# A change to a kernel

A Trainium2 kernel in Tile for eight cores. Each change is traced through the code before it is run; then its result is given, and at the end why.

## The inputs

From the reference program:

~~~python
D_MODEL = 1024
BATCH = 1
SEQ = 4096
DEPTH = 1
HEAD_DIM = 64
MIX_WIDTH = D_MODEL
ATTN_WIDTH = MIX_WIDTH // 2
ATTN_Q_HEADS = ATTN_WIDTH // HEAD_DIM
ATTN_KV_HEADS = 2
KV_WIDTH = ATTN_KV_HEADS * HEAD_DIM
WINDOW = 128
ATTN_BLOCK = 128
RWKV_WIDTH = MIX_WIDTH // 4
RWKV_HEADS = RWKV_WIDTH // HEAD_DIM
DECAY_LORA = 64
ICLR_LORA = 64
RWKV_LN_EPS = 64e-5
GLA_VAL_WIDTH = MIX_WIDTH // 4
GLA_HEADS = 4
GLA_VAL_DIM = GLA_VAL_WIDTH // GLA_HEADS
GLA_KEY_WIDTH = GLA_VAL_WIDTH // 2
GLA_KEY_DIM = GLA_KEY_WIDTH // GLA_HEADS
GLA_GATE_LORA = 16
GLA_GATE_NORMALIZER = 16.0
GLA_CHUNK = 64
IN_SPLITS = (ATTN_WIDTH, KV_WIDTH, KV_WIDTH, ATTN_WIDTH,
             3 * RWKV_WIDTH, RWKV_WIDTH,
             GLA_KEY_WIDTH, GLA_KEY_WIDTH, GLA_VAL_WIDTH, GLA_VAL_WIDTH)
IN_WIDTH = 2 * ATTN_WIDTH + 2 * KV_WIDTH + 4 * RWKV_WIDTH + 2 * GLA_KEY_WIDTH + 2 * GLA_VAL_WIDTH
NORM_EPS = 1e-6
kernel_name = "hybrid_swa_rwkv7_gla_parallel_heads"
~~~

The reference program's inputs, by name, type and shape, before any split over the cores:

~~~text
x: bfloat16 [1, 4096, 1024]
c: bfloat16 [1, 1024]
ada_w: bfloat16 [1, 1024, 3072]
ada_b: bfloat16 [1, 3072]
norm_pre: bfloat16 [1, 1024]
norm_post: bfloat16 [1, 1024]
w_in: bfloat16 [1, 1024, 3072]
w_out: bfloat16 [1, 1024, 1024]
attn_sinks: bfloat16 [1, 8]
rwkv_mu_rkv: bfloat16 [1, 768]
rwkv_mu_w: bfloat16 [1, 1024]
rwkv_mu_a: bfloat16 [1, 1024]
rwkv_w0: bfloat16 [1, 256]
rwkv_w1: bfloat16 [1, 1024, 64]
rwkv_w2: bfloat16 [1, 64, 256]
rwkv_a0: bfloat16 [1, 256]
rwkv_a1: bfloat16 [1, 1024, 64]
rwkv_a2: bfloat16 [1, 64, 256]
rwkv_k_k: bfloat16 [1, 256]
rwkv_k_a: bfloat16 [1, 256]
rwkv_r_k: bfloat16 [1, 4, 64]
rwkv_ln_w: bfloat16 [1, 256]
rwkv_ln_b: bfloat16 [1, 256]
gla_gk1: bfloat16 [1, 1024, 16]
gla_gk2: bfloat16 [1, 16, 128]
gla_gk_b: bfloat16 [1, 128]
gla_norm_w: bfloat16 [1, 64]
~~~

## The kernel

This version passes the check below. Parts that the changes do not touch are left out, as marked.

~~~python
import numpy as np
import ml_dtypes
from concourse import mybir, bass
from concourse.libnrt import (
    PhysicalAddress,
    get_dma_mask_from_physical,
    logical_to_physical_core_id,
)
BF = mybir.dt.bfloat16
F32 = mybir.dt.float32
U16 = mybir.dt.uint16
A = mybir.AluOpType
AF = mybir.ActivationFunctionType
AX = mybir.AxisListType
GROUPS = [list(range(8))]
ALL = ("core_a", "core_b", "hbm")
NP_BF = ml_dtypes.bfloat16
def input_shard_spec():
    return {"ada_w": (None, None, ALL), "ada_b": (None, ALL)}
def _constants():
    t = np.arange(128)
    ident = np.eye(128)
# ... lines 23 to 35 left out
        ident=ident,
# ... lines 37 to 72 left out
def _per_core():
    tab = np.zeros((8, 128, 12), np.float32)
    for c in range(8):
        tab[c, :, 0] = 1.0 if c > 0 else 0.0
        for j in range(1, 8):
            tab[c, :, j] = 1.0 if j == c else 0.0
    return tab
def kernel(tc, ins, outs, dbg=None):
# ... lines 81 to 92 left out
    V, S, P, PE = nc.vector, nc.scalar, nc.gpsimd, nc.tensor
# ... lines 94 to 98 left out
    ):
        S.preload_act_table_set("natural_log_exp_and_others")
        rot = [0]
        def bank(tag):
            if tag == "pB":
                rot[0] ^= 1
                tag = f"t{rot[0]}"
            return gr.tile([128, 512], F32, name=tag, tag=tag, bufs=2 if tag == "pA" else 1)
        def pair(p):
            if p == 2:
                return bank("t0"), bank("t1")
            if p == 3:
                return bank("pA"), bank("pA")
            return bank(f"w{p}a"), bank(f"w{p}b")
        def after(later, earlier):
            tc.add_manual_dep(later.ins, earlier.ins.name, mybir.DependencyInfo(mybir.DependencyClass.NoSync, mybir.DependencyReason.DATA), reason="table order")
# ... lines 115 to 118 left out
        def sb(shape, dt, name, pool=ap):
            return pool.tile(shape, dt, name=name, tag=share.get(name, name))
        rows_a = sb([19, 128], BF, "rows_a")
        S.dma_start(out=rows_a[0:8, :], in_=ins["c"][0].rearrange("(r p) -> r p", p=128))
        S.dma_start(out=rows_a[8:16, :], in_=ins["norm_pre"][0].rearrange("(r p) -> r p", p=128))
        S.dma_start(out=rows_a[16:19, :], in_=ins["ada_b"][0].rearrange("(r p) -> r p", p=128))
        cst = sb([128, cst_np.shape[1]], BF, "cst")
        def C(name):
            o, n = offs[name]
            return cst[:, o : o + n]
        arena = sb([128, 29696], BF, "arena", wp)
        W = {}
# ... lines 131 to 134 left out
        def win(k, col, n):
            for (lo, hi), t in W.items():
                if lo <= col and col + n <= hi:
                    return t[:, k, col - lo : col - lo + n]
# ... lines 139 to 141 left out
        TK = w_out_f[:, 0:4096].rearrange("p (a i n) -> p a i n", a=2, i=4)
        X = w_out_f[:, 4096:6144].rearrange("p (a i e n) -> p a i e n", a=2, i=4, e=2)
        GS = arena[:, 24576:28672].rearrange("p (a i n) -> p a i n", a=2, i=4)
# ... lines 145 to 151 left out
        xall_f = xall[:].rearrange("p r n -> p (r n)")
# ... lines 153 to 183 left out
        def load_w(lo, hi, eng):
            for (a, b), t in W.items():
                if a <= lo and hi <= b:
                    return eng.dma_start(out=t[:, :, lo - a : hi - a], in_=w_src[:, :, lo:hi])
# ... lines 188 to 193 left out
        Z = sb([128, 2, 8, 4, 64], BF, "Z")
# ... lines 195 to 209 left out
        ps = bank("pB")[:].bitcast(BF)
# ... lines 211 to 219 left out
        ps = bank("pB")
# ... lines 221 to 226 left out
        Q = nc.sync
        gate_dma = Q.dma_start(out=gk1[:], in_=ins["gla_gk1"][0].rearrange("(k p) n -> p k n", p=128))
        tc.add_manual_dep(gate_dma.ins, mine_inst.ins.name, mybir.DependencyInfo(mybir.DependencyClass.Sync, mybir.DependencyReason.DATA), reason="weights behind the broadcast")
        def load(*a_, **k_):
            d = Q.dma_start(*a_, **k_)
            after(d, gate_dma)
# ... lines 233 to 254 left out
        ps = bank("pB")[:].bitcast(BF)
# ... lines 256 to 258 left out
        def par(nm, j=0):
            o, n = rb[nm]
            return pvb[:, o + j : o + j + 1]
        def parn(nm):
            o, n = rb[nm]
            return pvb[:, o : o + n]
        with tc.collective(replica_groups=GROUPS, shared_outs=[ada_all[:]], sems=1) as cc:
            inc = cc.remote_dma_broadcast_einops(ada_all[:], ada_mine[:], remote_sem=cc.sems[0], repeat="R p f -> S p R f")
            cc.wait_inc(cc.sems[0], inc, acquire=[ada_all[:]])
        for u, nm in enumerate(("rwkv_mu_w", "rwkv_mu_a")):
            o, n = rb[nm]
            sl = slice(64 * u, 64 * u + 64)
            P.tensor_tensor(lora_s[:, :, sl], lora1[:, :, sl], pvb[:, o : o + n].unsqueeze(2).to_broadcast([128, 8, 64]), A.mult)
            P.tensor_tensor(lora1[:, :, sl], lora1[:, :, sl], lora_s[:, :, sl], A.subtract)
        lora_m = lora1
        ada = ada_all[:].rearrange("p r f -> p (r f)")
        mod = sb([128, 8], F32, "mod")
        V.scalar_tensor_tensor(mod[:], ada[:, 8:16], 1.0, pva[:, 8:16], A.add, A.mult)
        ssx = sb([128, 5], F32, "ssx")
        rsx = sb([128, 5], F32, "rsx")
# ... lines 279 to 281 left out
        for lo, hi in ((0, 2), (2, 5)):
            for i in range(lo, hi):
                src = xt[:, i, :] if i < 4 else xh
                if i % 2 == 0:
                    S.activation(xn[:, i, :], src, AF.Square, accum_out=ssx[:, i : i + 1])
                else:
                    after(V.tensor_tensor_reduce(xn[:, i, :], src, src, 1.0, 0.0, A.mult, A.add, ssx[:, i : i + 1]), mine_inst)
            S.activation(rsx[:, lo:hi], ssx[:, lo:hi], AF.Ln, scale=1.0 / 1024, bias=eps6[:])
            S.activation(rsx[:, lo:hi], rsx[:, lo:hi], AF.Exp, scale=-0.5)
            for i in range(lo, hi):
                src = xt[:, i, :] if i < 4 else xh
                V.tensor_scalar_mul(xn[:, i, :], src, rsx[:, i : i + 1])
        tbanks = [bank("pA"), bank("pA"), bank("pB"), bank("pB"), *pair(0), *pair(1)]
        for k in range(8):
            ps = tbanks[k][:, :].bitcast(BF)
            for i in range(5):
                o = 0 if i == 4 else 128 + 128 * i
                PE.transpose(ps[:, o : o + 128], xn[:, i, 128 * k : 128 * k + 128], C("ident"))
            if k % 2 == 0:
                V.tensor_scalar(hT[:, k, :], ps[:, 0:640], mod[:, k : k + 1], ada[:, k : k + 1], A.mult, A.add)
            else:
                S.activation(hT[:, k, :], ps[:, 0:640], AF.Identity, scale=mod[:, k : k + 1], bias=ada[:, k : k + 1])
        V.tensor_scalar_mul(hT[:, :, 127:128], hT[:, :, 127:128], tab[:, 0:1])
        ps = bank("pB")[:].bitcast(BF)
        PE.transpose(ps[:, 0:NR2], rows_c[:], C("ident")[0:NR2, 0:NR2])
        V.tensor_copy(pvb[:, NR1 : NR1 + NR2], ps[:, 0:NR2])
        omu = sb([128, 6], F32, "omu")
        V.tensor_scalar(omu[:], parn("rwkv_mu_rkv"), -1.0, 1.0, A.mult, A.add)
        hw0 = sb([128, 4], F32, "hw0")
        V.tensor_scalar_mul(hw0[:, 0:2], parn("rwkv_w0"), 0.5)
        V.tensor_scalar_mul(hw0[:, 2:4], parn("rwkv_a0"), 0.5)
        nkk = sb([128, 2], F32, "nkk")
        V.tensor_scalar_mul(nkk[:], parn("rwkv_k_k"), -1.0)
        hkk = sb([128, 2], F32, "hkk")
        V.tensor_scalar_mul(hkk[:], parn("rwkv_k_k"), 0.5)
        hka = sb([128, 4], F32, "hka")
        V.tensor_scalar_mul(hka[:, 0:2], parn("rwkv_k_a"), 0.5)
        V.tensor_scalar(hka[:, 2:4], parn("rwkv_k_a"), -0.5, 1.0, A.mult, A.add)
        hln = sb([128, 5], F32, "hln")
        V.tensor_scalar_mul(hln[:, 0:2], parn("rwkv_ln_w"), 1.0)
        V.tensor_scalar_mul(hln[:, 2:4], parn("rwkv_ln_b"), 1.0)
        V.tensor_scalar_mul(hln[:, 4:5], parn("gla_norm_w"), 1.0)
        ngkb = sb([128, 1], F32, "ngkb")
        V.tensor_scalar_mul(ngkb[:], parn("gla_gk_b"), -1.0)
        def project(col, n=128, rhs_lo=128, rhs_n=512):
            ps = bank("pA")
            for k in range(8):
                PE.matmul(ps[0:n, 0:rhs_n], win(k, col, n), hT[:, k, rhs_lo : rhs_lo + rhs_n], start=k == 0, stop=k == 7)
            return ps
        lastnle = []
        tanhs = []
        def tanh(o, i_, **kw):
            t = S.activation(o, i_, AF.Tanh, **kw)
            for l_ in lastnle:
                after(t, l_)
            tanhs.append(t)
        def shift_mix(j, o):
            col = 1280 + 128 * j
            ps = project(col)
            hp = bank("w1a")
            for k in range(8):
                PE.matmul(hp[:, 0:1], win(k, col, 128), hT[:, k, 127:128], start=k == 0, stop=k == 7)
            t1 = wk.tile([128, 514], BF, name="t1", tag="t1")
            mu = par("rwkv_mu_rkv", j)
            S.activation(t1[:, 2:514], ps[:], AF.Copy, scale=mu)
            S.activation(t1[:, 1:2], hp[:, 0:1], AF.Copy, scale=mu)
            V.scalar_tensor_tensor(o, ps[:], omu[:, j : j + 1], t1[:, 1:513], A.mult, A.add)
            return o
        rrk = sb([128, 4, 512], BF, "rrk")
# ... lines 351 to 353 left out
        kk2 = sb([128, 2], F32, "kk2")
        V.tensor_mul(kk2[:], parn("rwkv_k_k"), parn("rwkv_k_k"))
        b15 = sb([128, 2], F32, "b15")
        V.memset(b15[:, 0:1], 15.0 * float(np.log(2.0)))
        V.memset(b15[:, 1:2], 2.0**-62)
        alpha = []
        def key(p):
# ... lines 361 to 363 left out
            sq = wk.tile([128, 512], BF, name="sq", tag="bA", bufs=3)
            P.tensor_tensor(sq[:], kraw[p], kraw[p], A.mult)
            ps = bank("w1b")
            PE.matmul(ps[:], blk2[:, p, :], sq[:], start=True, stop=True)
            ssk = wk.tile([128, 512], F32, name="ssk", tag="fA")
# ... lines 369 to 371 left out
            rn = wk.tile([128, 512], F32, name="rn", tag="fB")
# ... lines 373 to 378 left out
        key(0)
        ps = bank("pA")
        for k in range(8):
            PE.matmul(ps[:], lora_m[:, k, :], hT[:, k, 128:640], start=k == 0, stop=False)
        for k in range(8):
            PE.matmul(ps[:], lora_s[:, k, :], hT[:, k, 127:639], start=False, stop=k == 7)
        lmid = sb([128, 512], BF, "lmid")
        S.copy(lmid[64:128, :], ps[64:128, :])
        tanh(lmid[0:64, :], ps[0:64, :])
        tha2 = sb([128, 2, 512], BF, "tha2")
        Dall = sb([128, 2, 8], F32, "Dall")
        hs = -0.5 * float(np.exp(-0.5))
        rr, vv, rt, at, bt, kt, bonus = [], [], [], [], [], [], []
        def project_rv(p):
            rv.append((shift_mix(0 + p, rrk[:, p, :]), shift_mix(4 + p, sb([128, 512], BF, f"vv{p}")[:])))
        rv = []
        lws = []
        for p in range(2):
            ps = bank("pB")
            PE.matmul(ps[:], w2a[:, 0, 128 * p : 128 * p + 128], lmid[:], start=True, stop=True)
            lw = wk.tile([128, 512], F32, name="lw", tag="fA")
# ... lines 400 to 408 left out
        def prepare(p):
            lw = lws[p]
            bcum = wk.tile([128, 512], F32, name="bcum", tag="fB")
# ... lines 412 to 419 left out
            def chunks(ap_):
                return ap_.rearrange("p (c t) -> p c t", t=64)
# ... lines 422 to 429 left out
            am = wk.tile([128, 512], BF, name="am", tag="bB", bufs=3)
# ... lines 431 to 434 left out
            km = wk.tile([128, 512], BF, name="km", tag="bC", bufs=3)
# ... lines 436 to 439 left out
            rkk = wk.tile([128, 512], BF, name="rkk", tag="rkk")
# ... lines 441 to 448 left out
        def add_bonus(p, rkk):
            ps = bank("pA")
            PE.matmul(ps[:], hblk[:, p, :], rkk[:], start=True, stop=True)
            bo = sb([128, 512], BF, f"bonus{p}")
            V.tensor_mul(bo[:], ps[:], vv[p])
            bonus.append(bo)
        QT = sb([128, 2, 8, 64], BF, "QT")
        MT = sb([128, 2, 8, 128], BF, "MT")
        P.memset(MT[:], 0.0)
        Yl = sb([128, 2, 8, 64], BF, "Yl")
        def chunk_phase(p):
            zr = Z[:, p].rearrange("p c a t -> p c (a t)")
            for i in range(4):
                ps = bank(f"w{p}{'ab'[i % 2]}")
                tok = slice(128 * i, 128 * i + 128)
                for n_, (src, m_) in enumerate(((vv[p], "center"), (bt[p], "ident"), (kt[p], "ident"), (at[p], "ident"))):
                    PE.matmul(ps[:, 128 * n_ : 128 * n_ + 128], src[:, tok], C(m_), start=True, stop=True)
                S.copy(TK[:, p, i, :], ps[:])
            blocks = [(i, c, slice(64 * c, 64 * c + 64), slice(128 * i + 64 * c, 128 * i + 64 * c + 64)) for i in range(4) for c in range(2)]
            UA = wk.tile([128, 4, 2, 2, 64], BF, name="UA", tag=f"UA{p}", bufs=1)
            Tt = wk.tile([128, 4, 2, 64], BF, name="Tt", tag=f"Tt{p}", bufs=1)
            AkV = wk.tile([128, 4, 2, 64], BF, name="AkV", tag=f"AkV{p}", bufs=1)
            def tview(t):
                return t[:].rearrange("p (i e t) -> p i e t", i=4, e=2)
            ps2 = bank(f"t{p}")
            for i, c, sl, tk in blocks:
                for e in range(2):
                    PE.matmul(ps2[sl, 128 * i + 64 * e : 128 * i + 64 * e + 64], Z[:, p, 2 * i + c, 2 * e, :], bt[p][:, tk], start=True, stop=True)
            V.tensor_tensor(UA[:, :, :, 1, :], tview(ps2), C("strict").unsqueeze(1).unsqueeze(1).to_broadcast([128, 4, 2, 64]), A.mult)
            for i in range(4):
                ps = bank(f"w{p}{'ab'[i % 2]}")
# ... lines 480 to 483 left out
            G4 = GS[:, p].rearrange("p i (m e x t) -> p i m e x t", m=2, e=2, x=2)
            V.tensor_tensor(Tt[:], G4[:, :, 0, :, 0, :], C("ident2").unsqueeze(1).unsqueeze(1).to_broadcast([128, 4, 2, 64]), A.add)
            ps2 = bank(f"t{p}")
            for i, c, sl, tk in blocks:
# ... lines 488 to 490 left out
            for st in range(6):
                uas = []
                if st < 5:
                    for hf, b_ in enumerate(pair(p)):
                        ua = b_[:].rearrange("p (i e x t) -> p i e x t", i=2, e=2, x=2)
                        uas.append(ua)
                        for i, c, sl, tk in blocks[4 * hf : 4 * hf + 4]:
                            for e in range(2):
                                U_ap = G4[sl, i, 0, e, 0, :] if st == 0 else UA[sl, i, e, 0, :]
                                A_ap = UA[sl, i, e, 1, :]
                                if st < 4:
                                    PE.matmul(ua[sl, i - 2 * hf, e, 0, :], A_ap, U_ap, start=True, stop=True)
                                PE.matmul(ua[sl, i - 2 * hf, e, 1, :], U_ap, A_ap, start=True, stop=True)
                if st > 0:
                    tp = tview(bank(f"t{p}"))
# ... lines 506 to 508 left out
                lo = 0 if st < 4 else 1
                for hf, ua in enumerate(uas):
                    S.copy(UA[:, 2 * hf : 2 * hf + 2, :, lo:2, :], ua[:, :, :, lo:2, :])
                if st > 0:
                    V.tensor_tensor(Tt[:], tp, Tt[:], A.add)
            for hf, b_ in enumerate(pair(p)):
                xp = b_[:].rearrange("p (i e n) -> p i e n", i=2, e=2)
                for i, c, sl, tk in blocks[4 * hf : 4 * hf + 4]:
                    for e in range(2):
                        PE.matmul(xp[sl, i - 2 * hf, e, 0:64], Tt[sl, i, e, :], TK[sl, p, i, 384 + 64 * e : 448 + 64 * e], start=True, stop=True)
                        PE.matmul(xp[sl, i - 2 * hf, e, 64:128], Tt[sl, i, e, :], AkV[sl, i, e, :], start=True, stop=True)
                S.copy(X[:, p, 2 * hf : 2 * hf + 2], xp)
            for c in range(2):
                qm, dy = (b_[:].rearrange("p (i n) -> p i n", i=4) for b_ in pair(p))
                sl = slice(64 * c, 64 * c + 64)
                for i in range(4):
                    for e in range(2):
                        es = slice(64 * e, 64 * e + 64)
                        W_ = X[sl, p, i, e, 0:64]
                        PE.matmul(qm[es, i, 64:128], W_, TK[sl, p, i, 128 + 64 * e : 192 + 64 * e], start=True, stop=True)
                        PE.matmul(qm[es, i, 0:64], W_, G4[sl, i, 0, e, 1, :], start=True, stop=True)
                for i in range(4):
                    for e in range(2):
# ... lines 532 to 535 left out
                        Kt = TK[sl, p, i, 256 + 64 * e : 320 + 64 * e]
                        PE.matmul(dy[es, i, 0:64], Bt, Uv, start=True, stop=False)
                        PE.matmul(dy[es, i, 0:64], Kt, Vt, start=False, stop=True)
                        PE.matmul(dy[es, i, 64:128], Uv, G4[sl, i, 0, e, 1, :], start=True, stop=False)
                        PE.matmul(dy[es, i, 64:128], Vt, G4[sl, i, 1, e, 1, :], start=False, stop=True)
                for e in range(2):
                    es = slice(64 * e, 64 * e + 64)
                    V.tensor_tensor(MT[es, p, c::2, es], qm[es, :, 64:128], C("ident2")[es].unsqueeze(1).to_broadcast([64, 4, 64]), A.add)
                V.tensor_tensor(DBp[:, p, c::2, 64:128], dy[:, :, 0:64], Dall[:, p, c::2].unsqueeze(2).to_broadcast([128, 4, 64]), A.mult)
                V.tensor_tensor(QT[:, p, c::2, :], qm[:, :, 0:64], rt[p][:].rearrange("p (c t) -> p c t", t=64)[:, c::2, :], A.add)
                S.copy(Yl[:, p, c::2, :], dy[:, :, 64:128])
        rkks = []
        for p in range(2):
# ... lines 549 to 553 left out
        P.memset(Zq, 0.0)
        ps = bank("pA")
        for k in range(8):
            PE.matmul(ps[0:16, :], gk1[:, k, :], hT[:, k, 128:640], start=k == 0, stop=k == 7)
        gkm = xall_f[0:16, 3072:3584]
        S.copy(gkm, ps[0:16, :])
        ps = bank("pA")
        PE.matmul(ps[:], gk2[:], gkm, start=True, stop=True)
        gnz = sb([128, 512], F32, "gnz")
        V.tensor_scalar(gnz[:], ps[:], -1.0, ngkb[:], A.mult, A.add)
        gab = wk.tile([128, 512], F32, name="gab", tag="fA")
# ... lines 565 to 570 left out
        V.tensor_scalar_mul(gnz[:], gnz[:], -1.0 / 16.0)
        V.tensor_tensor_scan(gb[:], ones_c[:, 0:1].to_broadcast([128, 512]), gnz[:], 0.0, A.mult, A.add)
        gb4 = gb[:].rearrange("p (i t) -> p i t", t=128)
        gd = wk.tile([128, 512], F32, name="gd", tag="fB")[:].rearrange("p (i t) -> p i t", t=128)
        V.tensor_tensor(gd, gb4, gb4[:, :, 63:64].to_broadcast([128, 4, 128]), A.subtract)
        V.tensor_scalar(gd, gd, 80.0, -80.0, A.min, A.max)
        gep = wk.tile([128, 512], BF, name="gep", tag="t1")
        gem = wk.tile([128, 512], BF, name="gem", tag="t1")
# ... lines 579 to 592 left out
        for j in range(7):
            P.tensor_scalar_mul(idt[:, j, :], C("ident"), tab[:, j + 1 : j + 2])
        for lo, n in ((0, 128), (128, 512)):
            ps = project(512, 128, lo, n)
            for g in range(2):
                S.copy(k_aug[0:64, g, lo : lo + n], ps[64 * g : 64 * g + 64, 0:n])
        def q_proj(g):
            ps = project(128 * g)
            for e in range(2):
                S.activation(q_aug[0:64, 2 * g + e, :], ps[64 * e : 64 * e + 64, :], AF.Copy, scale=0.125)
# ... lines 603 to 605 left out
        for i in range(5):
            ps = bank("pA")
            for k in range(8):
                PE.matmul(ps[:, 0:128], hT[:, k, 128 * i : 128 * i + 128], win(k, 640, 128), start=k == 0, stop=k == 7)
            S.copy(Va[:, i, :], ps[:, 0:128])
        dV = sb([128, 4, 128], BF, "dV")
        V.tensor_tensor(dV[:], Va[:, 1:5, :], Va[:, 0:4, :], A.subtract)
# ... lines 613 to 616 left out
        V.memset(sk[:], 0.0)
        o, _ = rb["sinks"]
        V.tensor_copy(sk[0:8, :], C("ident")[0:8, 0:8])
        V.tensor_tensor(sk[0:8, :], sk[0:8, :], pvb[0:8, o : o + 1].to_broadcast([8, 8]), A.mult)
        ps = bank("pA")
        PE.matmul(ps[:, 0:8], ones_c[:], sk[:], start=True, stop=True)
        V.tensor_copy(sinks[:], ps[:, 0:8])
        nsinks = sb([128, 8], F32, "nsinks")
        V.tensor_scalar_mul(nsinks[:], sinks[:], -1.0)
        for p in range(2):
            add_bonus(p, rkks[p])
        xr_ = sb([128, 384], BF, "xchg_r")
        xchg = [xr_[:, 0:192], xr_[:, 192:384]]
        xchg_g = sb([128, 66], BF, "xchg_g")
        def scan(p, tag):
            V.tensor_copy(Pst[:, p, 0, 0:64], C("ident2"))
            for ch in range(8):
                ps = tag()
                PE.matmul(ps[:, 0:128], MT[:, p, ch, :], Pst[:, p, ch, :], start=True, stop=True)
                V.scalar_tensor_tensor(Pst[:, p, ch + 1, :], ps[:, 0:128], Dall[:, p, ch : ch + 1], DBp[:, p, ch, :], A.mult, A.add)
            for e in range(2):
                es = slice(64 * e, 64 * e + 64)
                V.tensor_copy(Mbd[es, p, es], Pst[es, p, 8, 0:64])
            ps = tag()
            PE.matmul(ps[:, 0:128], Mbd[:, p, :], C("ident"), start=True, stop=True)
            V.tensor_copy(xchg[p][:, 0:128], ps[:, 0:128])
            V.tensor_copy(xchg[p][:, 128:192], Pst[:, p, 8, 64:128])
        gg = sb([128, 8], F32, "gg")
        V.tensor_mul(gg[:], ada[:, 16:24], parn("norm_post"))
        gg_hi = sb([128, 8], BF, "gg_hi")
        gg_lo = sb([128, 8], BF, "gg_lo")
        V.tensor_copy(gg_hi[:], gg[:])
        V.tensor_sub(gg_lo[:], gg[:], gg_hi[:])
        gg_row = sb([128, 1024], BF, "gg_row")
        for hf in range(2):
            ps = bank("pA")
            for k in range(4):
                kk = 4 * hf + k
                PE.matmul(ps[:, 128 * k : 128 * k + 128], gg_hi[:, kk : kk + 1].to_broadcast([128, 128]), C("ident"), start=True, stop=False)
                PE.matmul(ps[:, 128 * k : 128 * k + 128], gg_lo[:, kk : kk + 1].to_broadcast([128, 128]), C("ident"), start=False, stop=True)
            S.copy(gg_row[:, 512 * hf : 512 * hf + 512], ps[:])
        scan(0, lambda: bank("t0"))
        scan(1, lambda: bank("t1"))
        xa_r = xall_f[:, 0:3072].rearrange("p (r f) -> p r f", r=8)
        xa = [xa_r[:, :, 0:192], xa_r[:, :, 192:384]]
        xa_g = xall_f[:, 3072:3600].rearrange("p (r f) -> p r f", r=8)
        def exchange(dst, src):
            with tc.collective(replica_groups=GROUPS, shared_outs=[dst], sems=1) as cc:
                inc = cc.remote_dma_broadcast_einops(dst, src[:], remote_sem=cc.sems[0], repeat="R p f -> S p R f")
                cc.wait_inc(cc.sems[0], inc, acquire=[dst])
        GT, Yloc = [], []
        for p in range(2):
            gp, yp = pair(2)
            for ch in range(8):
                for e in range(2):
                    es = slice(64 * e, 64 * e + 64)
                    cs = slice(64 * ch, 64 * ch + 64)
                    PE.matmul(gp[es, cs], Pst[es, p, ch, 0:64], QT[es, p, ch, :], start=True, stop=True)
                    PE.matmul(yp[es, cs], Pst[es, p, ch, 64:128], QT[es, p, ch, :], start=True, stop=True)
            g_ = sb([128, 512], BF, f"GT{p}")
            S.copy(g_[:], gp[:])
            y_ = sb([128, 512], BF, f"Yloc{p}")
            V.tensor_tensor(y_[:], yp[:], Yl[:, p, :, :].rearrange("p c t -> p (c t)"), A.add)
            GT.append(g_)
            Yloc.append(y_)
        un = sb([128, 4, 512], BF, "un")
        exchange(xa_r, xr_)
        att = sb([128, 4, 512], BF, "att")
        exps = []
        table = [reload]
        def texp(*a_, **k_):
            t = S.activation(*a_, **k_)
            after(t, table[0])
            exps.append(t)
        def attend(i, g, cur, prv):
            for h4 in range(4):
                lq = q_aug[:, 4 * g + h4, 128 * i : 128 * i + 128]
                hs_ = slice(128 * h4, 128 * h4 + 128)
                PE.matmul(prv[:, hs_], lq, k_aug[:, g, 128 * i : 128 * i + 128], start=True, stop=True)
                PE.matmul(cur[:, hs_], lq, k_aug[:, g, 128 * i + 128 : 128 * i + 256], start=True, stop=True)
            V.copy_predicated(cur[:].rearrange("p (h t) -> p h t", h=4), prevm[:].unsqueeze(1).to_broadcast([128, 4, 128]), prv[:].rearrange("p (h t) -> p h t", h=4))
            nm = wk.tile([128, 4], F32, name="nm", tag="nm", bufs=4)
            V.tensor_reduce(nm[:], cur[:].rearrange("p (h t) -> p h t", h=4), AX.X, A.max)
            skg = sinks[:, 4 * g : 4 * g + 4]
            V.scalar_tensor_tensor(nm[:], nm[:], -1.0, nsinks[:, 4 * g : 4 * g + 4], A.mult, A.min)
            es_ = wk.tile([128, 4], F32, name="es", tag="es", bufs=4)
            V.tensor_tensor(es_[:], skg, nm[:], A.add)
            texp(es_[:], es_[:], AF.Exp)
            rs = wk.tile([128, 4], F32, name="rs", tag="rs", bufs=4)
            Pm = wk.tile([128, 512], BF, name="Pm", tag="bA", bufs=3)[:].rearrange("p (h t) -> p h t", h=4)
            for h4 in range(4):
                hs_ = slice(128 * h4, 128 * h4 + 128)
                texp(Pm[:, h4, :], cur[:, hs_], AF.Exp, bias=nm[:, h4 : h4 + 1], accum_out=rs[:, h4 : h4 + 1])
            def rest():
                V.tensor_tensor(rs[:], rs[:], es_[:], A.add)
                V.reciprocal(rs[:], rs[:])
                dg = wk.tile([128, 512], BF, name="dg", tag="bC", bufs=3)[:].rearrange("p (h t) -> p h t", h=4)
                pt = cur
                for h4 in range(4):
                    hs_ = slice(128 * h4, 128 * h4 + 128)
                    V.tensor_scalar_mul(dg[:, h4, :], C("ident"), rs[:, h4 : h4 + 1])
                    PE.matmul(pt[:, hs_], Pm[:, h4, :], dg[:, h4, :], start=True, stop=True)
                PT = wk.tile([128, 4, 128], BF, name="PT", tag="PT")
                S.copy(PT[:].rearrange("p h t -> p (h t)"), pt[:])
                PTc = wk.tile([128, 512], BF, name="PTc", tag="bB", bufs=3)[:].rearrange("p (h t) -> p h t", h=4)
                V.tensor_tensor(PTc, PT[:], C("causal_t").unsqueeze(1).to_broadcast([128, 4, 128]), A.mult)
                op = cur
                for e in range(2):
                    o = op[64 * e : 64 * e + 64, 0:256]
                    PE.matmul(o, Va[:, i, 64 * g : 64 * g + 64], PT[:, e::2, :], start=True, stop=False)
                    PE.matmul(o, dV[:, i, 64 * g : 64 * g + 64], PTc[:, e::2, :], start=False, stop=True)
                S.copy(att[:, 2 * g : 2 * g + 2, 128 * i : 128 * i + 128], op[:, 0:256].rearrange("p (u t) -> p u t", u=2))
            return rest
        epsr = sb([128, 1], F32, "epsr")
# ... lines 731 to 734 left out
        def fold_rwkv():
            ps = bank("t1")
            V.tensor_copy(Hall[:, 0, :].rearrange("p (u n) -> p u n", u=2), xa_r[:, 0, :].rearrange("p (u n) -> p u n", u=2)[:, :, 128:192])
            for j in range(1, 7):
                for p in range(2):
                    o = ps[:, 256 * p + 64 * (j % 4) : 256 * p + 64 * (j % 4) + 64]
                    PE.matmul(o, xa[p][:, j, 0:128], Hall[:, j - 1, 64 * p : 64 * p + 64], start=True, stop=True)
                    V.tensor_tensor(Hall[:, j, 64 * p : 64 * p + 64], o, xa[p][:, j, 128:192], A.add)
            ps = bank("t1")
            for j in range(7):
                PE.matmul(ps[:, 0:128], idt[:, j, :], Hall[:, j, :], start=j == 0, stop=j == 6)
# ... lines 746 to 748 left out
        def head_norm(m, h, yb, mb):
            yp, mp = bank(yb), bank(mb)
            cols = slice(256 * h, 256 * h + 256)
            for u in range(2):
                o = yp[:, 256 * u : 256 * u + 256]
                if m == 0:
                    PE.matmul(o, SinBD[:, u, :], GT[u][:, cols], start=True, stop=False)
                    PE.matmul(o, C("ident"), Yloc[u][:, cols], start=False, stop=True)
                else:
                    PE.matmul(o, SgBD[:, 128 * u : 128 * u + 128], qg[:, cols], start=True, stop=False)
                    PE.matmul(o, C("ident"), Gloc[:, u, cols], start=False, stop=True)
            yr = wk.tile([128, 1024], BF, name="yr", tag=f"UA{m}", bufs=1)
            ysq, ri = yr[:, 0:512], yr[:, 512:1024]
            S.activation(ysq, yp[:], AF.Square)
            PE.matmul(mp[:], C("mean_blk"), ysq, start=True, stop=True)
            lr = wk.tile([128, 512], F32, name="lr", tag="fB")
            texp(lr[:], mp[:], AF.Ln, bias=epsg[:] if m else epsr[:])
            texp(ri, lr[:], AF.Exp, scale=-0.5)
            if m:
                V.scalar_tensor_tensor(un[:, 2:4, cols], yp[:].rearrange("p (u n) -> p u n", u=2), hln[:, 4:5], ri.rearrange("p (u n) -> p u n", u=2), A.mult, A.mult)
            else:
                for u in range(2):
                    us = slice(256 * u, 256 * u + 256)
                    V.scalar_tensor_tensor(un[:, u, cols], yp[:, us], hln[:, u : u + 1], ri[:, us], A.mult, A.mult)
                    V.scalar_tensor_tensor(un[:, u, cols], un[:, u, cols], hln[:, 2 + u : 3 + u], bonus[u][:, cols], A.add, A.add)
        ps = project(2304)
        gq = sb([128, 512], BF, "gq")
        S.activation(gq[:], ps[:], AF.Copy, scale=float(32.0**-0.5))
        ps_k = project(2432)
        gkt = sb([128, 512], BF, "gkt")
        S.copy(gkt[:], ps_k[:])
        Vg = sb([128, 4, 256], BF, "Vg")
        for i in range(4):
            ps = bank("pA")
            for k in range(8):
                PE.matmul(ps[:, 0:256], hT[:, k, 128 + 128 * i : 256 + 128 * i], win(k, 2560, 256), start=k == 0, stop=k == 7)
            S.copy(Vg[:, i, :], ps[:, 0:256])
        pv00 = attend(0, 0, bank("w0a"), bank("w1b"))
        pv00()
        pv01 = attend(0, 1, bank("w0b"), bank("w1b"))
        pv01()
        pv10 = attend(1, 0, bank("w1a"), bank("w1b"))
        pv10()
        pv11 = attend(1, 1, bank("w0a"), bank("w1b"))
        pv11()
        V.tensor_mul(gkt[:], gkt[:], gem[:])
        for h in range(4):
            hs_ = slice(32 * h, 32 * h + 32)
            eng = V if h % 2 == 0 else P
            eng.tensor_mul(Zq[hs_, :, h, :], gq[hs_, :].rearrange("p (i t) -> p i t", t=128), gep[hs_, :].rearrange("p (i t) -> p i t", t=128))
        qg = sb([128, 512], BF, "qg")
        V.tensor_mul(qg[:], gq[:], gef[:])
        ktok = sb([128, 4, 128], BF, "ktok")
        ps_t = bank("pB")
        for i in range(4):
            tok = slice(128 * i, 128 * i + 128)
            PE.matmul(ps_t[:, tok], gkt[:, tok], C("ident"), start=True, stop=True)
        S.copy(ktok[:].rearrange("p i t -> p (i t)"), ps_t[:])
        for i in range(4):
            tok = slice(128 * i, 128 * i + 128)
            ps = bank("pB")
            PE.matmul(ps[:], gkt[:, tok], Zq[:, i, :, :].rearrange("p h t -> p (h t)"), start=True, stop=True)
            graw = wk.tile([128, 512], BF, name="graw", tag=("Tt0", "AkV0", "Tt1", "AkV1")[i], bufs=1)
            S.copy(graw[:], ps[:])
            P.tensor_tensor(Gat[:, i, :].rearrange("p (h t) -> p h t", h=4), graw[:].rearrange("p (h t) -> p h t", h=4), C("causal_t").unsqueeze(1).to_broadcast([128, 4, 128]), A.mult)
        Rst = sb([128, 5, 64], BF, "Rst")
        Rf = sb([128, 64], F32, "Rf")
        for i in range(4):
            ps = bank("pB")
            for h in range(4):
                PE.matmul(ps[32 * h : 32 * h + 32, 0:64], ktok[:, i, 32 * h : 32 * h + 32], Vg[:, i, 64 * h : 64 * h + 64], start=True, stop=True, tile_position=(0, 32 * h))
            nxt = gde[:, i + 1 : i + 2]
            if i == 0:
                V.tensor_scalar_mul(Rf[:], ps[:, 0:64], nxt)
            else:
                V.tensor_tensor(Rf[:], ps[:, 0:64], Rf[:], A.add)
                V.tensor_scalar_mul(Rf[:], Rf[:], nxt)
            V.tensor_copy(Rst[:, i + 1, :], Rf[:])
        V.tensor_copy(xchg_g[:, 0:64], Rf[:])
        V.tensor_copy(xchg_g[:, 64:65], gde[:, 5:6])
        V.memset(xchg_g[:, 65:66], 0.0)
        Gloc = arena[:, 28672:29696].rearrange("p (u n) -> p u n", u=2)
        for u in range(2):
            ps = bank("pB")
            for i in range(4):
                for e in range(2):
                    h = 2 * u + e
                    o = ps[64 * e : 64 * e + 64, 128 * i : 128 * i + 128]
                    PE.matmul(o, Vg[:, i, 64 * h : 64 * h + 64], Gat[:, i, 128 * h : 128 * h + 128], start=True, stop=i == 0)
                    if i > 0:
                        PE.matmul(o, Rst[:, i, :], Zq[:, i, h, :], start=False, stop=True)
            S.copy(Gloc[:, u, :], ps[:])
        exchange(xa_g, xchg_g)
        nc.sync.dma_start(out=w_out[:], in_=ins["w_out"][0].rearrange("(k p) n -> p k n", p=128))
        xr = Z[:].rearrange("p a c z t -> p (a c z t)").rearrange("p (i d) -> p i d", i=4)
        nc.sync.dma_start(out=xr, in_=x[0, bass.ds(pid * 512, 512), :].rearrange("(i p) d -> p i d", p=128))
        ot = xr
        sga = sb([128, 4, 512], BF, "sga")
        sgr = sb([128, 2, 512], BF, "sgr")
        sgg = sb([128, 2, 512], BF, "sgg")
        ng = [0]
        sgt = sb([128, 2, 512], BF, "sgt")
        def gate(col, dst, u, h):
            ps = bank("pA")
            for v in range(2):
                for k in range(8):
                    PE.matmul(ps[:, 256 * v : 256 * v + 256], win(k, col + 128 * v, 128), hT[:, k, 128 + 256 * h : 384 + 256 * h], start=k == 0, stop=k == 7)
            ng[0] ^= 1
            e_ = arena[:, 25472 + 1024 * ng[0] : 26496 + 1024 * ng[0]].bitcast(F32)
            S.activation(e_, ps[:], AF.Exp, scale=-1.0)
            sg = sgt[:, ng[0], :].rearrange("p (v n) -> p v n", v=2)
            S.activation(e_, e_, AF.Ln, bias=1.0)
            S.activation(sgt[:, ng[0], :], e_, AF.Exp, scale=-1.0)
            o = dst[:, u : u + 2, 256 * h : 256 * h + 256]
            V.tensor_copy(o, ps[:].rearrange("p (v n) -> p v n", v=2))
            V.tensor_tensor(o, o, sg, A.mult)
        Sg = sb([128, 64], F32, "Sg")
        Sga = sb([128, 64], F32, "Sga")
        gDr = sb([128, 8], F32, "gDr")
        def fold_gla():
            gm = arena[:, 6144:7040].bitcast(F32).rearrange("p (n j) -> p n j", j=7)
            gsc = arena[:, 7040:7936].bitcast(F32).rearrange("p (n j) -> p n j", j=7)
            pass
            P.tensor_copy(gDr[:, 0:7], xa_g[:, 0:7, 64])
            P.memset(gDr[:, 0:1], 0.0)
            P.tensor_copy(gm, xa_g[:, 0:7, 0:64].rearrange("p j n -> p n j"))
            gdb = arena[:, 7936:8832].bitcast(F32).rearrange("p (n j) -> p n j", j=7)
            P.tensor_copy(gdb, gDr[:, 0:7].unsqueeze(1).to_broadcast([128, 64, 7]))
            V.tensor_tensor_scan(gsc.rearrange("p n j -> p (n j)"), gdb.rearrange("p n j -> p (n j)"), gm.rearrange("p n j -> p (n j)"), 0.0, A.mult, A.add)
            V.tensor_tensor(gsc, gsc, tab[:, 1:8].unsqueeze(1).to_broadcast([128, 64, 7]), A.mult)
            V.tensor_reduce(Sga[:], gsc, AX.X, A.add)
            for h in range(4):
# ... lines 881 to 883 left out
        def apply_gates(i):
            cols = slice(128 * i, 128 * i + 128)
            for t, dst in ((sga, att[:, :, cols]), (sgr, un[:, 0:2, cols]), (sgg, un[:, 2:4, cols])):
                V.tensor_mul(dst, dst, t[:, :, cols])
        def finish(i, pr):
            banks = pair(pr)
            tok = slice(128 * i, 128 * i + 128)
            yps = []
            s2 = wk.tile([128, 2], F32, name="s2", tag="s2")
            def proj(hf, ks):
                for k in ks:
                    PE.matmul(banks[hf][:], att[:, k, tok] if k < 4 else un[:, k - 4, tok], w_out[:, k, 512 * hf : 512 * hf + 512], start=k == 0, stop=k == 7)
            if i < 2:
                for ks in (range(4), range(4, 6), range(6, 8)):
                    proj(0, ks)
                    proj(1, ks)
            for hf in range(2):
                ps = banks[hf]
                if i >= 2:
                    proj(hf, range(8))
                S.activation(jk[:], ps[:], AF.Square, accum_out=s2[:, hf : hf + 1])
                o1 = wk.tile([128, 512], BF, name="o1", tag="o1", bufs=2)
                V.tensor_tensor(o1[:], ps[:], gg_row[:, 512 * hf : 512 * hf + 512], A.mult)
                yps.append(o1)
            s1 = wk.tile([128, 1], F32, name="s1", tag="s1")
            V.tensor_tensor(s1[:], s2[:, 0:1], s2[:, 1:2], A.add)
            texp(s1[:], s1[:], AF.Ln, scale=1.0 / 1024, bias=eps6[:])
            texp(s1[:], s1[:], AF.Exp, scale=-0.5)
            for hf in range(2):
                fs = slice(512 * hf, 512 * hf + 512)
                V.scalar_tensor_tensor(ot[:, i, fs], yps[hf][:], s1[:], xr[:, i, fs], A.mult, A.add)
        fold_rwkv()
        gate(2048, sgr, 0, 0)
        fold_gla()
        gate(768, sga, 0, 0)
        gate(1024, sga, 2, 0)
        gate(2816, sgg, 0, 0)
        head_norm(0, 0, "t0", "pA")
        head_norm(1, 0, "t1", "pA")
        apply_gates(0)
        finish(0, 0)
        apply_gates(1)
        finish(1, 1)
        pv20 = attend(2, 0, bank("w0b"), bank("w1b"))
        pv20()
        pv21 = attend(2, 1, bank("w1a"), bank("w1b"))
        pv21()
        pv30 = attend(3, 0, bank("w0a"), bank("w1b"))
        pv30()
        pv31 = attend(3, 1, bank("w0b"), bank("w1b"))
        pv31()
        gate(2048, sgr, 0, 1)
        gate(768, sga, 0, 1)
        gate(1024, sga, 2, 1)
        gate(2816, sgg, 0, 1)
        head_norm(0, 1, "t0", "pA")
        head_norm(1, 1, "t1", "pA")
        apply_gates(2)
        finish(2, 3)
        apply_gates(3)
        finish(3, 2)
        tc.no_sync_barrier()
        parts = ((0, 0, 512), (0, 512, 1024), (1, 0, 1024), (2, 0, 1024), (3, 0, 512), (3, 512, 1024))
        recv = [arena[:, 7168 * i : 7168 * i + 7168].rearrange("p (r d) -> p r d", r=7) for i in range(4)]
        out_v = out[0].rearrange("(r i p) d -> i p r d", r=8, p=128)
        with tc.collective(replica_groups=GROUPS, shared_outs=recv, sems=len(parts)) as cc:
            for arm in tc.SwitchCoreId([mybir.EngineType.Pool], n=256):
                r = arm.logical % 8
                base = arm.logical - r
                dst = logical_to_physical_core_id(base, arm.node_id_4)
                to = PhysicalAddress.from_phys(dst)
                def mask(q):
                    return get_dma_mask_from_physical(logical_to_physical_core_id(base + q, arm.node_id_4), dst)
                if r:
                    for q, (i, lo, hi) in enumerate(parts):
                        cc.remote_dma(recv[i][:, r - 1, lo:hi], ot[:, i, lo:hi], remote_sem=cc.sems[q], pid=to.pnc, routing_id=arm.pa.rid, dma_engine_mask=mask(r))
                else:
                    cc.wait_entry_barrier(synchronizes=recv)
                    n = sum(bin(mask(q)).count("1") for q in range(1, 8))
                    for q, (i, lo, hi) in enumerate(parts):
                        cc.wait_inc(cc.sems[q], n, acquire=[recv[i][:, :, lo:hi]])
            for i, lo, hi in parts:
                nc.sync.dma_start(out=out_v[i][:, 0, lo:hi], in_=ot[:, i, lo:hi], cond=(pid == 0), cond_hint=True)
                nc.sync.dma_start(out=out_v[i][:, 1:8, lo:hi], in_=recv[i][:, :, lo:hi], cond=(pid == 0), cond_hint=True)
~~~

## The check

Each version is built for the chip and then run in the instruction-level simulator with its race detector on. The run must end, and the outputs must be finite and agree with the reference within bounds. A version can fail by a data race, a semaphore race, a deadlock, NaN or inf, wrong values, a read of memory that it has not written, or a refusal by the build. The simulator fills memory that was never written with NaN and refuses most reads of bytes that still belong to an earlier tile. Tile gives a tile its slot at its first write; tiles of one tag take their slots in the order in which the code first writes them, while other ready work may be reordered; a deadlock over slots is found when the kernel is built.

## Change 1, to the kernel above

~~~diff
--- before.py
+++ after.py
@@ -641,29 +641,8 @@
             PE.matmul(ps[:, 0:128], Mbd[:, p, :], C("ident"), start=True, stop=True)
             V.tensor_copy(xchg[p][:, 0:128], ps[:, 0:128])
             V.tensor_copy(xchg[p][:, 128:192], Pst[:, p, 8, 64:128])
-        gg = sb([128, 8], F32, "gg")
-        V.tensor_mul(gg[:], ada[:, 16:24], parn("norm_post"))
-        gg_hi = sb([128, 8], BF, "gg_hi")
-        gg_lo = sb([128, 8], BF, "gg_lo")
-        V.tensor_copy(gg_hi[:], gg[:])
-        V.tensor_sub(gg_lo[:], gg[:], gg_hi[:])
-        gg_row = sb([128, 1024], BF, "gg_row")
-        for hf in range(2):
-            ps = bank("pA")
-            for k in range(4):
-                kk = 4 * hf + k
-                PE.matmul(ps[:, 128 * k : 128 * k + 128], gg_hi[:, kk : kk + 1].to_broadcast([128, 128]), C("ident"), start=True, stop=False)
-                PE.matmul(ps[:, 128 * k : 128 * k + 128], gg_lo[:, kk : kk + 1].to_broadcast([128, 128]), C("ident"), start=False, stop=True)
-            S.copy(gg_row[:, 512 * hf : 512 * hf + 512], ps[:])
         scan(0, lambda: bank("t0"))
         scan(1, lambda: bank("t1"))
-        xa_r = xall_f[:, 0:3072].rearrange("p (r f) -> p r f", r=8)
-        xa = [xa_r[:, :, 0:192], xa_r[:, :, 192:384]]
-        xa_g = xall_f[:, 3072:3600].rearrange("p (r f) -> p r f", r=8)
-        def exchange(dst, src):
-            with tc.collective(replica_groups=GROUPS, shared_outs=[dst], sems=1) as cc:
-                inc = cc.remote_dma_broadcast_einops(dst, src[:], remote_sem=cc.sems[0], repeat="R p f -> S p R f")
-                cc.wait_inc(cc.sems[0], inc, acquire=[dst])
         GT, Yloc = [], []
         for p in range(2):
             gp, yp = pair(2)
@@ -680,6 +659,13 @@
             GT.append(g_)
             Yloc.append(y_)
         un = sb([128, 4, 512], BF, "un")
+        xa_r = xall_f[:, 0:3072].rearrange("p (r f) -> p r f", r=8)
+        xa = [xa_r[:, :, 0:192], xa_r[:, :, 192:384]]
+        xa_g = xall_f[:, 3072:3600].rearrange("p (r f) -> p r f", r=8)
+        def exchange(dst, src):
+            with tc.collective(replica_groups=GROUPS, shared_outs=[dst], sems=1) as cc:
+                inc = cc.remote_dma_broadcast_einops(dst, src[:], remote_sem=cc.sems[0], repeat="R p f -> S p R f")
+                cc.wait_inc(cc.sems[0], inc, acquire=[dst])
         exchange(xa_r, xr_)
         att = sb([128, 4, 512], BF, "att")
         exps = []
@@ -785,12 +771,10 @@
             S.copy(Vg[:, i, :], ps[:, 0:256])
         pv00 = attend(0, 0, bank("w0a"), bank("w1b"))
         pv00()
+        pv10 = attend(1, 0, bank("w1a"), bank("w1b"))
+        pv10()
         pv01 = attend(0, 1, bank("w0b"), bank("w1b"))
         pv01()
-        pv10 = attend(1, 0, bank("w1a"), bank("w1b"))
-        pv10()
-        pv11 = attend(1, 1, bank("w0a"), bank("w1b"))
-        pv11()
         V.tensor_mul(gkt[:], gkt[:], gem[:])
         for h in range(4):
             hs_ = slice(32 * h, 32 * h + 32)
@@ -839,10 +823,12 @@
                         PE.matmul(o, Rst[:, i, :], Zq[:, i, h, :], start=False, stop=True)
             S.copy(Gloc[:, u, :], ps[:])
         exchange(xa_g, xchg_g)
+        pv11 = attend(1, 1, bank("w0a"), bank("w1b"))
         nc.sync.dma_start(out=w_out[:], in_=ins["w_out"][0].rearrange("(k p) n -> p k n", p=128))
         xr = Z[:].rearrange("p a c z t -> p (a c z t)").rearrange("p (i d) -> p i d", i=4)
         nc.sync.dma_start(out=xr, in_=x[0, bass.ds(pid * 512, 512), :].rearrange("(i p) d -> p i d", p=128))
         ot = xr
+        pv11()
         sga = sb([128, 4, 512], BF, "sga")
         sgr = sb([128, 2, 512], BF, "sgr")
         sgg = sb([128, 2, 512], BF, "sgg")
@@ -918,24 +904,38 @@
         gate(768, sga, 0, 0)
         gate(1024, sga, 2, 0)
         gate(2816, sgg, 0, 0)
+        gate(2048, sgr, 0, 1)
+        gate(768, sga, 0, 1)
+        pv20 = attend(2, 0, bank("w0b"), bank("w1b"))
+        pv20()
+        gate(2816, sgg, 0, 1)
+        gg = sb([128, 8], F32, "gg")
+        V.tensor_mul(gg[:], ada[:, 16:24], parn("norm_post"))
+        gg_hi = sb([128, 8], BF, "gg_hi")
+        gg_lo = sb([128, 8], BF, "gg_lo")
+        V.tensor_copy(gg_hi[:], gg[:])
+        V.tensor_sub(gg_lo[:], gg[:], gg_hi[:])
+        gg_row = sb([128, 1024], BF, "gg_row")
+        for hf in range(2):
+            ps = bank("pA")
+            for k in range(4):
+                kk = 4 * hf + k
+                PE.matmul(ps[:, 128 * k : 128 * k + 128], gg_hi[:, kk : kk + 1].to_broadcast([128, 128]), C("ident"), start=True, stop=False)
+                PE.matmul(ps[:, 128 * k : 128 * k + 128], gg_lo[:, kk : kk + 1].to_broadcast([128, 128]), C("ident"), start=False, stop=True)
+            S.copy(gg_row[:, 512 * hf : 512 * hf + 512], ps[:])
         head_norm(0, 0, "t0", "pA")
+        gate(1024, sga, 2, 1)
+        pv30 = attend(3, 0, bank("w1a"), bank("w1b"))
         head_norm(1, 0, "t1", "pA")
+        pv21 = attend(2, 1, bank("w1a"), bank("w1b"))
+        pv21()
+        pv30()
+        pv31 = attend(3, 1, bank("w0b"), bank("w1b"))
         apply_gates(0)
         finish(0, 0)
+        pv31()
         apply_gates(1)
         finish(1, 1)
-        pv20 = attend(2, 0, bank("w0b"), bank("w1b"))
-        pv20()
-        pv21 = attend(2, 1, bank("w1a"), bank("w1b"))
-        pv21()
-        pv30 = attend(3, 0, bank("w0a"), bank("w1b"))
-        pv30()
-        pv31 = attend(3, 1, bank("w0b"), bank("w1b"))
-        pv31()
-        gate(2048, sgr, 0, 1)
-        gate(768, sga, 0, 1)
-        gate(1024, sga, 2, 1)
-        gate(2816, sgg, 0, 1)
         head_norm(0, 1, "t0", "pA")
         head_norm(1, 1, "t1", "pA")
         apply_gates(2)
~~~

### Trace

1. The hunks, in order.
   - a: removes the `gg`, `gg_hi`, `gg_lo`, `gg_row` block (two `pA` banks) and the `xa_r`, `xa`, `xa_g`, `exchange` definitions from around `scan`.
   - b: puts the `xa_r` definitions and `exchange` after `un`, just before `exchange(xa_r, xr_)`.
   - c: orders attention 00, 10, 01. `pv11` leaves this place.
   - d: `attend(1, 1, w0a, w1b)` after `exchange(xa_g, xchg_g)`. `pv11()` comes after the `w_out` and `xr` loads.
   - e: gates of half 1 come early, `pv20` before `gg`, and the `gg` block before `head_norm(0, 0)`. `attend(3, 0)` moves from `w0a` to `w1a`. `pv21` is opened and called before `pv30()`. `pv31` is opened before `finish(0, 0)` and called after it.

2. Hunks a and b. The views are Python slices of `xall_f`, and their first use is `exchange(xa_r, xr_)`, below the new definition. `scan` writes `xchg[p]` and uses neither `xa` nor `gg`. Closed for the names.

3. Moved `gg` block. Who writes its sources? `ada` comes from the early broadcast and `parn("norm_post")` from `pvb`. The first reader of `gg_row` is `V.tensor_tensor(o1[:], ps[:], gg_row[...])` in `finish(0, 0)`, below the new place. `share` is left out, so whether any of these names shares a tag cannot be checked. Each `pA` bank is filled and copied out at once, and the pair of matmuls per column range is start then stop. Nothing fails in the printed lines.

4. Hunk c. Banks run 00 on `w0a`, 10 on `w1a`, 01 on `w0b`. Each `rest` is called before the next `attend`, so no tile of these is held while another is opened. Closed by `pv10()` standing before `pv01 = ...`.

5. Hunk d. `pv11` holds `w0a`. Between `attend` and `pv11()` only two DMAs are traced, and `w_out` overlays `TK` and `X`, neither of which attention reads. Closed.

6. Early gates. `gate(..., 1)` writes columns 256 to 511 of `sga`, `sgr`, `sgg`. `apply_gates(0)` and `(1)` read columns 0 to 255, and `apply_gates(2)` comes later. All four half-1 gates stand before it. `e_` alternates between arena offsets 25472 and 26496 through `ng`, over dead `GS` columns. `pv20` uses `w0b` and is closed by `pv20()`. Closed.

7. `pv30` and `pv21`. The order is:
   - `pv30 = attend(3, 0, bank("w1a"), bank("w1b"))`
   - `head_norm(1, 0, "t1", "pA")`
   - `pv21 = attend(2, 1, bank("w1a"), bank("w1b"))`
   - `pv21()`
   - `pv30()`

   `bank` gives `bufs=2 if tag == "pA" else 1`, so `w1a` has one slot. Call the first tile T30 and the second T21. Question: when is T30 released? Its accessors include those of its `rest`: `pt = cur` for four matmuls, the `S.copy` to `PT`, `op = cur` for the values, and the copy to `att`. All belong to `pv30()`, so the first write of T21, `PE.matmul(cur[:, hs_], lq, ...)`, waits for them.

8. Could the scheduler bring `pv30()` forward? Its scores and `Pm` are complete without T21, and bringing ready work forward is allowed, so T30 alone is not yet a cycle. The other tiles decide. `dg` is `tag="bC", bufs=3`, and `PT` and `PTc` are likewise tagged. The `dg` tiles are created in `rest`, and code order runs `pv21()` then `pv30()`. Tiles of one tag are first written in code order, so dg21 must be written before dg30. Three buffers give room but do not change that order.
   - dg21 is written by `V.tensor_scalar_mul(dg[:, h4, :], C("ident"), rs[...])`, whose `rs` is the accumulator of `texp(Pm..., cur[:, hs_], ...)` on T21.
   - That needs T21 written, which needs T30 released.
   - T30's release needs `PE.matmul(pt[:, hs_], Pm, dg)` of `pv30()`, which needs dg30.
   - dg30 waits behind dg21.

   The cycle T21 → T30 release → dg30 → dg21 → T21 closes. No reordering of ready work opens it, since none of its members becomes ready. `PT` and `PTc` repeat it.

9. `pv31` and `finish(0, 0)`. `pair(0)` is `w0a`, `w0b`, and `pv31` holds `w0b` until `pv31()`, traced after `finish(0, 0)`. Does this cycle too? `finish` takes tags `s2`, `o1`, `s1`, while `pv31()` takes `bC`, `PT`, `bB`. No shared tag forces `finish` first, so `pv31()` could be pulled ahead. This one may schedule and is not counted as a fault.

10. Remaining accesses. `pv31` writes `att` columns 384 to 511, and `finish(0, 0)` reads columns 0 to 127, so they are disjoint. The only semaphore written by hand in the changed lines is `cc.sems[0]` in `exchange`, which moves unchanged. Space shows no growth, since every moved tile existed before.

11. Weighing. One fault is certain on every schedule: the single `w1a` slot is held by the unfinished `pv30`, while `pv21`, which needs that slot, must write its `dg` first. The build meets it when slots are assigned, before any simulated value or race. The forecast is a deadlock found at build.

Verdict before the run: it deadlocks (chance of passing: 4 in 100).

### Result

The version deadlocked.

~~~text
concourse.bass_interp.DeadlockException: Deadlock detected!
Tile w1a_2600 (needed by I-2603, InstMatmult from kernel.py::682) is waiting for a slot of tag 'w1a' (without tag= or offset=, a tile's tag is its name) of pool 'gr' (bufs=1); all of that tag's slots are held by w1a_2564.
Tile w1b_2664 (needed by I-2665, InstMatmult from kernel.py::681) is waiting for a slot of tag 'w1b' (without tag= or offset=, a tile's tag is its name) of pool 'gr' (bufs=1); all of that tag's slots are held by w1b_2601.
Tile w0b_2690 (needed by I-2696, InstMatmult from kernel.py::881) is waiting for a slot of tag 'w0b' (without tag= or offset=, a tile's tag is its name) of pool 'gr' (bufs=1); all of that tag's slots are held by w0b_2663.
If the tiles on a line above must be live at the same time, raise bufs= for their tag or give some of them another tag.
Core 0, ins I-2605, InstMatmult from kernel.py::682 deadlocked waiting for instruction I-2603, InstMatmult from kernel.py::682 to start in instruction I-2605
Core 0, ins I-2607, InstMatmult from kernel.py::682 deadlocked waiting for instruction I-2603, InstMatmult from kernel.py::682 to start in instruction I-2607
Core 0, ins I-2610, InstCopyPredicated from kernel.py::683 deadlocked waiting for instruction I-2607, InstMatmult from kernel.py::682 to complete in instruction I-2610
Core 0, ins I-2610, InstCopyPredicated from kernel.py::683 deadlocked waiting for instruction I-2605, InstMatmult from kernel.py::682 to complete in instruction I-2610
Core 0, ins I-2610, InstCopyPredicated from kernel.py::683 deadlocked waiting for instruction I-26
~~~

## Trying a fix

Steps 7 and 8 found it: `w1a_2600` is T21, needed by I-2603, and `w1a_2564` is T30. `w1b_2664` and `w0b_2690` queue behind it. The message is cut. `pv30` needs a bank free across `pv21`: `w0a`, as before the change.

~~~diff
--- before.py
+++ after.py
@@ -926,5 +926,5 @@
         head_norm(0, 0, "t0", "pA")
         gate(1024, sga, 2, 1)
-        pv30 = attend(3, 0, bank("w1a"), bank("w1b"))
+        pv30 = attend(3, 0, bank("w0a"), bank("w1b"))
         head_norm(1, 0, "t1", "pA")
         pv21 = attend(2, 1, bank("w1a"), bank("w1b"))
~~~

`pv11()` has closed `w0a`, and its next user is `finish(0, 0)`, after `pv30()`. T21 can then be written, so dg21 and dg30 follow in code order; three `bA` buffers cover both `Pm` tiles. The remaining risk is `finish(0, 0)` wanting `w0b` before `pv31()` is traced. They share no printed tag, so `pv31()` can be scheduled first. The bank count does not change. A pass is likely. Chance of passing: 86 in 100.

The patched version passed the check.

The run confirms that the `w1a` conflict was the fault that stopped the build, and that `pv31`, open on `w0b` across `finish(0, 0)`, schedules as the forecast expected; the patched version was not run on a chip. The patch cures the fault. It gives up only the change's bank for `pv30`: the early opening and the moved gates stay. No run tested the other hunks alone.

## Why change 1 failed

The deciding rule is the one given under "The check": tiles of one tag are first written in the order of the code, so `dg` of `pv30()` could not be written ahead of `dg` of `pv21()`. The shown part of the message prints the slot waits, not that order.

In the first kernel each `attend` was followed at once by its own call, and `attend(3, 0, ...)` used `w0a`.

On a chip. The build stops while the instructions are being ordered, so no program exists and nothing reaches a chip.

The trace in hindsight. The forecast before the first run was right, and by the right cause: step 8 joined the one `w1a` slot to the `bC` write order. Steps 7 and 8 are the deciding steps, and both hold.

Step 9 left it open whether `finish(0, 0)`, traced while `pv31` holds `w0b`, would schedule. The patched version keeps that placement and passes, so step 9 was right not to count it as a fault.

Step 3 left the tags of `share` open; the printed message names no such tile, and the patched version passes with the `gg` block in its new place.

To carry over. When a helper is split into an opening call and a delayed `rest`, check, for each tag whose slots may all be held by open helpers, that a holder's `rest` comes before the next tile of that tag is opened; if it comes later, check whether the write order of another shared tag, or a data dependence, bars the scheduler from moving it ahead.
